# A change to a kernel

A Trainium2 kernel in raw Bass. Each change is traced through the code before it is run; then its result is given, and at the end why.

## The inputs

From the reference program:

~~~python
D_MODEL = 1024
BATCH = 1
SEQ = 512
DEPTH = 1
N_HEADS = 8
HEAD_DIM = D_MODEL // (2 * N_HEADS)
V_DIM = 2 * HEAD_DIM
ATT_QK_WIDTH = N_HEADS * 2 * HEAD_DIM
ATT_V_WIDTH = N_HEADS * V_DIM
ROPE_DIM = HEAD_DIM // 4
ROPE_THETA = 500000.0
Q_BLOCK = 128
POOL_WINDOWS = (2, 4, 8, 16)
N_POOL_GROUPS = 4
POOL_GROUP_IN = 128
POOL_WIDTH = N_POOL_GROUPS * POOL_GROUP_IN
POOL_GROUP_OUT = D_MODEL // N_POOL_GROUPS
N_BRANCHES = 2
D_FF = 4 * D_MODEL
IN_WIDTH = 2 * ATT_QK_WIDTH + ATT_V_WIDTH + POOL_WIDTH + N_BRANCHES * D_MODEL
RMS_EPS = 1e-6
SB_HEADS = 8
SB_HEAD_DIM = 64
SB_WIDTH = SB_HEADS * SB_HEAD_DIM
CONV_WIDTH = D_MODEL // 2
CONV_K = 3
MEM_LEN = 256
MEM_HEADS = 4
MEM_HEAD_DIM = D_MODEL // MEM_HEADS
FFN_HIDDEN = -(-8 * D_MODEL // (3 * 256)) * 256
EPS = 1e-6
IN_SPLITS = (SB_WIDTH, SB_WIDTH, SB_WIDTH, CONV_WIDTH, CONV_WIDTH, CONV_WIDTH, D_MODEL, D_MODEL)
IN_WIDTH_2 = sum(IN_SPLITS)
_drawn_inputs = setup_inputs
def setup_inputs(seed=0):
    out = dict(first_inputs(seed))
    for name, value in second_inputs(seed + 1).items():
        if name != "x":
            out[name + "_2"] = value
    return out
def setup_inputs(seed=0):
    import zlib
    import numpy as np
    out = dict(_drawn_inputs(seed))
    spreads = {}
    factors = {'lam_k1': 3.373,
     'lam_q2': 3.578,
     'subln_g': 5.017,
     'norm_mem_q_2': 8.0,
     'norm_mem_kv_2': 7.405,
     'norm_ffn_2': 8.0}
    for name, (base, spread) in spreads.items():
        noise = np.random.default_rng([zlib.crc32(name.encode()), seed]).standard_normal(out[name].shape)
        drawn = base * np.exp(spread * noise) if base else spread * noise
        out[name] = __import__('jax').numpy.asarray(drawn.astype(out[name].dtype))
    for name, factor in factors.items():
        out[name] = (out[name] * factor).astype(out[name].dtype)
    return out
~~~

## The kernel

This version passes the check below. Parts that the changes do not touch are left out, as marked.

~~~python
import math
from contextlib import ExitStack
import numpy as np
import concourse.bass as bass
from concourse import mybir
F32 = mybir.dt.float32
F32R = mybir.dt.float32r
I32 = mybir.dt.int32
ALU = mybir.AluOpType
ACT = mybir.ActivationFunctionType
AX = mybir.AxisListType.X
P = 128
S = 512
D = 1024
EPS = 1e-6
HEAD = 64
NEG = -1.0e30
LAM_INIT = 0.8 - 0.6 * math.exp(-0.3 * 0)
SUB = 1.0 - LAM_INIT
POOL_W = (2, 4, 8, 16)
TWO_PI = 2.0 * math.pi
C1 = 6.28125
C2 = float(np.float32(int((TWO_PI - C1) * 2 ** 20)) / 2 ** 20)
C3 = float(TWO_PI - C1 - C2)
MAGIC = 12582912.0
PI = 3.1415925
MEM = 256
MSC = 1.0 / math.sqrt(256)
SHUF = [j + 8 if j % 16 < 8 else j - 8 for j in range(32)]
G_ATTN, G_MLP, G_FIN, G_MIX, G_MQ, G_MKV, G_FFN, G_OUT, G_PS, G_SUB, G_CONV = 0, 8, 16, 24, 32, 40, 48, 56, 64, 72, 73
N_GAIN = 85
K_ID, K_MA, K_MB, K_CNT, K_F, K_SGN = 0, 128, 640, 768, 798, 799
N_CONST = 800
N_CNT = 30
ROT = slice(48, 80)
NRAW, NW = 3, 3
TABLES = {ACT.Exp: ("exp_and_others", "natural_log_exp_and_others"), ACT.Tanh: ("exp_and_others",),
          ACT.Ln: ("natural_log_exp_and_others",), ACT.Sigmoid: ("sigmoid_and_others",), ACT.Sin: ("trig_and_small",),
          ACT.Silu: ("silu_and_others",)}
ORDER_A = ("q0 k0 q1 k1 q2 k2 q3 k3 u0 a0 b0 q4 k4 q5 k5 w0 u1 a1 b1 q6 k6 q7 k7 w1 a2 b2 u2 a3 b3 a4 u3 w2 b4 a5 b5 "
           "a6 w3 b6 a7 b7")
NAMES_A = {"q": "q", "k": "k", "a": "g0", "b": "g1", "u": "pool", "w": "wp"}
HEADS_A = [(NAMES_A[word[0]], int(word[1])) for word in ORDER_A.split()]
FIRST_A, WAIT_A, PACE_A, BACKLOG = 6, 2, 7, 6
SPARE = -1
FREED_BY = {2: 0, 3: 1, 4: 2, 5: 3, 7: 4}
GROUPS = ((0, 1), (2,), (3,))
RUNS_A = ((0, (2, 1)), (3, (3, 0)))
TURNS_A = ((4, (2,)), (7, (1, 0)), (9, (3,)))
TURNS_LAST = ((4, (2,)), (7, (1, 0, 3)))
PLACE_A = (2, 1, 3, 0)
ISSUE_A = {2: ((0, 1, 0), (1, 2, 0), (0, 1, 1), (1, 2, 1), (0, 1, 2), (1, 2, 2), (0, 2, 0), (1, 1, 0), (0, 2, 1), (1, 1, 1),
               (0, 2, 2), (1, 1, 2)),
           3: ((0, 0, 0), (1, 3, 0), (0, 0, 1), (0, 0, 2), (1, 3, 1), (0, 3, 0), (1, 3, 2), (0, 3, 1), (1, 0, 0), (0, 3, 2),
               (1, 0, 1), (1, 0, 2))}
STAGES_B = (("fail_b", 1), ("weights_b", 2), ("turn_b", 4), ("wt_b", 5))
CLOSING_B = (("pv_b", 6), ("out_b", 7))
PACE_B = 3
ORDER_B = "q0 k0 u0 q1 k1 c0 g0 u1 c1 q2 k2 g1 q3 k3 u2 c2 g2 u3 c3 g3"
NAMES_B = {"q": "qb", "k": "kb", "u": "ub", "c": "gc", "g": "gb"}
# ... lines 61 to 66 stand in the diff
SLOTS, AHEAD = 10, 6
SUM_AT, ADDED, EARLY = (0, 1, 2, 5), 1, 7
PLACES = (0, 3, 1, 2, 0, 2, 0, 1)
HALF_S = S // 2
LAST_DOWN = ((0, 2), (1, 2), (0, 3), (1, 3), *((n, q) for n in range(2, 8) for q in (2, 3)))
MID, MID_FIRST, MID_PAIRS = 100, 4, 12
AHEAD_M = 6
RAW_MLP = {("up", 0): (0, 1, 2, 0, 1, 2, 0, 1), ("dn", 0): (2, 0, 1, 2, 0, 2, 0, 1), ("dn", 8): PLACES, ("dn", 16): (0, 3, 0, 0, 2, 1, 0, 2),
           ("dn", 24): (1, 2, 2, 1, 0, 2, 1, 0)}
FIRST = 288
PARTS = (slice(0, FIRST), slice(FIRST, S))
WIDTHS = (FIRST, S - FIRST)
ADDS = (("mlp", 7), ("c1", 7), ("c2", 7), *(("attn", k) for k in range(1, 8)))
ROWS = 2
def plan():
    u = [("va0", 0, 512), ("va", (0, 0), 512)]
    u += [("va", (h, kp), 1024) for h in range(2) for kp in range(4) if (h, kp) != (0, 0)]
    for kind, i in HEADS_A:
        u.append((kind, i, 256 if kind == "wp" else 1024))
    u += [("wo", n, 1024) for n in range(8)]
    def up(q):
        return [("up", 8 * q + n, 1024) for n in range(8)]
    def down(q):
        return [("dn", 8 * q + n, 1024) for n in range(8)]
    def sevens(p0, p1):
        return [("su", (p, j), S) for p in range(p0, p1) for j in range(7)]
    u += up(0) + down(0) + sevens(MID_FIRST, 12) + down(1) + sevens(12, 16)
    u += [("dn", 8 * q + n, 1024) for n, q in LAST_DOWN]
    u += [("vb", (0, kp), 1024) for kp in range(4)]
    u += [(name, p, 1024) for name, p in PAIRS_B]
    for n in range(2):
        u += [("sa", n, 1024), ("sb", n, 1024), ("bb", n, 512)]
    u += [("ba", n, 512) for n in range(2)]
    for n in range(2, 8):
        u += [("sa", n, 1024), ("sb", n, 1024), ("bb", n, 512), ("ba", n, 512)]
    u += [("mx", n, 1024) for n in range(8)]
    u += [("km", n, 1024) for n in range(8)]
    u += [("vm", (0, kp), 1024) for kp in range(4)]
    u += [("qm", n, 1024) for n in range(8)]
    u += [("vm", (1, kp), 1024) for kp in range(4)]
    u += [("om", n, 1024) for n in range(8)]
    return u
def tail():
    def plain(name, n, width):
        return [(name, n, 0, S), (name, n, 1, width - S)]
    t = []
    for f in range(DIRECT):
        t += plain("fg", f, 1024) + plain("fu", f, 1024)
    t += [("st", f, j, S) for f in range(DIRECT, 16) for j in range(7)]
    for n in range(8):
        t += plain("f0", n, 1024)
    t += [("st", f, j, S) for f in range(16, 22) for j in range(7)]
    for n in range(8):
        t += plain("f1", n, 1024)
    for n in range(8):
        t += plain("f2", n, 768)
    return t
class Places:
    def __init__(self, units):
        self.slot, self.free_after, self.third, self.nth, self.loads = [], [], [], [], []
        self.pair_nth, self.last_in_slot, self.last_in_third, self.count = {}, {}, {}, [0] * (NRAW + 1)
        wide, half, cycle, raw = 0, 0, (), 0
        third_of = {(name, i + n): t for (name, i), row in RAW_MLP.items() for n, t in enumerate(row)}
        self.plain_held, self.pair_held = [0] * (NRAW + 1), [0, 0]
        for v, (name, i, width) in enumerate(units):
            if name == "su":
                if units[v - 1][0] != "su":
                    half, cycle = 0, (0, 1, 2, 3, *(4 + 2 * ((wide + n // 2) % NW) + n % 2 for n in range(6)))
                keys = (cycle[half % SLOTS],)
                half += 1
                if units[v + 1][0] != "su":
# ... lines 138 to 141 left out
            self.slot.append(keys[0])
            self.free_after.append(max(self.last_in_slot.get(k, -1) for k in keys))
            for k in keys:
                self.last_in_slot[k] = v
            if name == "su":
                self.third.append(None)
                self.nth.append(None)
                if i[1] == 0:
                    self.seven_loads(v, i[0])
            else:
# ... lines 152 to 154 left out
                self.third.append(third)
                self.nth.append(self.count[third])
                self.loads.append(("unit", v, third, max(self.plain_held[third], self.pairs_over(third))))
# ... lines 158 to 162 left out
    def seven_loads(self, v, p):
# ... lines 164 to 167 left out
        self.loads.append(("b22", key, None, max(behind, self.plain_held[2])))
        self.loads.append(("pair", key, side, max(behind, self.plain_held[side])))
# ... lines 170 to 172 left out
class Order:
# ... lines 174 to 187 left out
    def put(self, *step):
        assert step[0] != "diff_hi" or step[1] == 0 or ("wp", step[1] - 1, 1) in self.emitted
        self.steps.append(step)
        self.emitted.add(step)
    def chain(self, n, *steps):
        self.later(n, "chain", list(steps))
    def one_of_chains(self):
        if self.chains:
            steps = self.chains.pop(0)
            self.put(*steps.pop(0))
            if steps:
                self.chains.append(steps)
# ... lines 200 to 207 left out
    def later(self, n, *step, first=False):
        at = self.jobs.setdefault(self.clock + n, [])
        at.insert(0 if first else len(at), step)
    def tick(self):
        self.clock += 1
        for step in self.jobs.pop(self.clock - 1, ()):
            if step[0] == "chain":
                self.chains.append(step[1])
# ... lines 216 to 223 left out
    def tail_loads(self):
        out, held, n_plain, last_pair = [], {}, 0, 0
        for q, (name, n, part, _) in enumerate(self.items):
            if name == "st" and part == 0:
# ... lines 228 to 235 left out
                else:
                    out.append(("sums", n, 2, behind))
                out.append(("b22", n, 2, behind_2))
                out.append(("pair", n, side, max(behind, held.get(side, 0))))
# ... lines 240 to 243 left out
            elif name != "st" and part == 0:
# ... lines 245 to 248 left out
                out.append((name, n, third, max(held.get(third, 0), last_pair if third == 2 else 0)))
# ... lines 250 to 346 left out
    def bank(self, step):
        self.freed_by.append(step)
# ... lines 349 to 365 left out
            if beside > 0:
                self.until("mix_y", 2 * beside - 1)
                self.until("sum_a", 2 * beside - 1)
            self.pool_product(beside, 1)
        self.split_to(u, NW)
        self.settle_units(self.split)
        self.put("mm", u, g, 1)
    def pool_product(self, i, j):
        self.put("wp", i, j)
        self.put("wp_out", i, j)
    def sums_soon(self):
        return any(step[0] == "ss_a" for n in range(2) for step in self.jobs.get(self.clock + n, ()))
    def v_gemm(self, name, half, n_tok, between, ahead=(NW,) * 4):
        for kp in range(4):
            self.tick()
            if (name, half, kp) == ("va", 0, 0):
                u = self.take("va0", 0)
                self.put("v_first", u)
            u = self.take(name, (half, kp), ahead[kp])
            for m in range(n_tok):
                self.put("vmm", u, m)
                for step in between.get((kp, m), ()):
                    self.put(*step)
    def build(self):
        self.put("ones")
        for k in range(8):
            self.put("x0", k)
            if k == 0:
                self.put("gains")
            if k < NRAW:
                self.load()
        for k in range(8):
            self.put("xsplit", 0, k)
            if k in (0, 1, 2, 5, 7):
                self.split_one()
            if k == 0:
                self.put("x_first_lo")
            if k == 1:
                self.put("consts")
            if k >= 2:
                self.put("sq", "attn", k - 2)
            if k >= 4:
                self.put("add", "attn", k - 3)
        self.put("lam_prod")
        self.put("half_gains")
        for k in (6, 7):
            self.put("add", "attn", k - 1)
            self.put("sq", "attn", k)
            if k == 6:
                self.split_one()
        self.put("add", "attn", 7)
        self.put("acc_hi", "attn")
        self.put("acc_lo", "attn")
        self.v_gemm("va", 0, 4, {(3, 0): [("lam",)], (3, 2): [("norm", "attn")]}, ahead=(NW, NW, NW, NW - 1))
        between = {(0, 1): [("cols", "attn"), *(("vev", "va", 0, m) for m in range(4))]}
        for k in range(9):
            at = between.setdefault((1 + k // 4, k % 4), [])
            if k < 8:
                at.append(("x_mul", k))
            if k > 0:
                at.append(("x_lo", k - 1))
        self.v_gemm("va", 1, 4, between, ahead=(NW - 1, NW, NW, NW))
        for n, tick in enumerate((0, 1, 3)):
            self.later(tick, "angles", n)
        self.later(5, "sines")
        for m in range(4):
            self.later(2 + m, "vev", "va", 1, m)
        self.heads_a()
        self.close_a()
        self.mlp()
        self.block_b()
# ... lines 437 to 443 stand in the diff
                self.later(o + at, "run_a", h, run[0])
                for i in run:
                    self.later(o + at, "scores_a", h, i)
                for kind, n in (("exp_a", 1), ("weights_a", 2)):
                    for i in run:
                        self.later(o + at + n, kind, h, i)
            for at, turn in TURNS_A if h < 7 else TURNS_LAST:
                for n, kind in enumerate(("turn_a", "wt_a")):
                    for i in turn:
# ... lines 453 to 460 stand in the diff
    def rotate(self, p):
        if p > 0:
            self.later(1, "rot_in", p)
        if p == 0:
            for n, kind in ((2, "rot_raw"), (2, "rot_shuf"), (3, "rot_sin"), (3, "rot_add"), (4, "rot_hi"), (3, "rot_lo"),
                            (3, "rot_out"), (4, "rot_back")):
                self.later(n, kind, p)
        else:
            kinds = ("rot_raw", "rot_shuf", "rot_sin", "rot_add", "rot_hi", "rot_lo", "rot_out")
            for n, kind in enumerate(kinds):
                self.later(2 + n, kind, p)
    def heads_a(self):
        done, gated = {}, {}
        for n, (kind, i) in enumerate(HEADS_A):
            if n == FIRST_A:
                done = self.attention_a(self.clock + WAIT_A)
            if kind in ("q", "k"):
                w = int(kind == "k")
                self.gemm(kind, i, ("qk", i, w))
                self.later(0, "qk", i, w)
                if i == 1:
                    for j in ((0, 1), (2, 3))[w]:
                        self.later(1, "rot_first", j)
                if i % 2 == 1 and w == 1:
                    self.rotate(i // 2)
            elif kind == "g0":
                if i in FREED_BY:
                    self.until("mix_y", FREED_BY[i])
                    self.until("sum_lo", FREED_BY[i])
                self.gemm(kind, i, ("gate", i, 0))
                self.later(0, "gate", i, 0)
            elif kind == "g1":
                if i > 0:
                    self.until("mix_y", i - 1)
                self.gemm(kind, i, ("gate", i, 1))
                self.later(0, "gate", i, 1)
                gated[i] = self.clock
                if ("wp", i // 2, 1) in self.emitted:
                    self.chain(1, ("mix_y", i))
                    self.merge_a(i, max(done[i] + 1, self.clock + 2))
            elif kind == "pool":
                if i > 0:
                    self.until("diff_lo", i - 1)
                self.gemm("pool", i, ("pool_in", i))
                self.later(0, "pool_in", i)
                self.chain(1, *(("win", i, j) for j in range(i + 1)), ("diff", i), ("diff_hi", i), ("diff_lo", i))
            else:
                self.until("diff_lo", i)
                if i > 0:
                    self.until("mix_y", 2 * i - 2)
                    self.until("sum_a", 2 * i - 2)
                while self.sums_soon():
                    self.tick()
                self.beside = i
                for h in (2 * i, 2 * i + 1):
                    if h in gated:
                        self.chain(2 + h % 2, ("mix_y", h))
                        self.merge_a(h, max(done[h] + 1, self.clock + 4))
    def residual(self, name, i, n, step):
        self.gemm(name, i, step)
        self.put(*step)
    def close_a(self):
        self.put("x1", 1)
        for n in range(3):
            step = ("residual", "wo", n)
            g = self.bank(step) if n < 2 else SPARE
            self.tick()
            u = self.unit_of[step] = self.take("wo", n, NW - n)
            self.put("part", u, g, 0, 4)
            self.tick()
            self.put("part", u, g, 4, 6)
        self.until("sum_lo", 6)
        self.put("x1", 0)
        self.drain()
        for k in range(2, 8):
            self.put("x1", k)
        for n in range(8):
            step = ("residual", "wo", n)
            if n < 3:
                self.put("part", self.unit_of[step], self.turn_of.get(step, SPARE), 6, 8)
                self.put(*step)
                self.split_one()
            else:
                self.residual("wo", n, n, step)
            self.put("xsplit", 1, n)
            self.put("sq", "mlp", n)
        self.put("add", "mlp", 7)
        self.put("acc_hi", "mlp")
        self.put("acc_lo", "mlp")
    def up(self, f):
        self.gemm("up", f, ("up", f))
    def down(self, q):
        for n in range(8):
            self.residual("dn", 8 * q + n, n, ("residual", "dn", 8 * q + n))
    def down_both(self):
        for n, q in LAST_DOWN:
            step = ("residual", "dn", 24 + n)
            g = self.bank(step) if q == 2 else self.turn_of[step]
            self.tick()
            u = self.unit_of[step] = self.take("dn", 8 * q + n)
            self.put("mm", u, g, 0)
            self.tick()
            self.split_to(u, NW)
            self.settle_units(self.split)
            self.put("mm", u, g, 1)
            if q == 2:
                continue
            self.put(*step)
            self.put("sq", "c1", n)
# ... lines 570 to 579 stand in the diff
            for n, kinds in enumerate((("h",), ("a_hi", "s13"), ("s2", "s4"), ("a_lo", "s_hi"), ("s_lo",))):
                for kind in kinds:
                    self.later(start + 5 * kt + n, kind, section, kt)
    def up_out(self, f):
        self.put("up", f)
        self.later(0, "up_hi", f)
        self.later(1, "up_lo", f, first=True)
    def seven_up(self, p):
        f = MID + p
        for j in range(7):
            self.tick()
            if j == 0:
                for n, kind in ((3, "one_out"), (3, "w_less"), (3, "v_less"), (4, "c22"), (5, "c11"), (6, "c12"), (6, "relu_b"),
                                (7, "c21"), (7, "square_b"), (7, "relu_a"), (8, "hi_b"), (8, "square_a"), (9, "lo_b"),
                                (9, "hi_a"), (10, "lo_a")):
                    self.later(n, kind, f)
            self.put("seventh", f, j, self.take("su", (p, j)))
    def mlp(self):
        self.up(0)
        self.put("norm", "mlp")
        self.up_out(0)
        self.prepare_sums(0, 1)
        for f in range(1, 8):
            self.up(f)
            self.up_out(f)
        self.down(0)
        for p in range(MID_FIRST, 12):
            self.seven_up(p)
        self.down(1)
        for p in range(12, 16):
            self.seven_up(p)
        self.down_both()
    def attention_b(self, start):
        for t in range(12):
            p, g = t // 3, t % 3
            o = start + t * PACE_B - self.clock
            self.later(o, "scores_b", p, g)
            for kind, n in STAGES_B:
                self.later(o + n, kind, p, g)
            if g == 2:
# ... lines 620 to 626 stand in the diff
                at.append(("xn_mul", k))
            if k > 0:
                at.append(("xn_lo", k - 1))
        between[2, 3].append(("cols", "mix"))
        self.v_gemm("vb", 0, 4, between)
        for m in range(4):
            self.later((1, 1, 3, 3)[m], "vev", "vb", 0, m)
        self.later(4, "norm2b")
        for k in range(8):
            self.later(8 + 3 * k, "scale_x", k)
        self.put("mask_b")
        evac = {"qb": ("qk_b", 0), "kb": ("qk_b", 1), "ub": ("conv_u",), "gc": ("conv_g",), "gb": ("conv_y",)}
        for name, p in PAIRS_B:
            step = (evac[name][0], p, *evac[name][1:])
            self.gemm(name, p, step)
            self.later(0, *step)
            if name in ("qb", "kb"):
                self.later(0, "stack", p, int(name == "kb"))
            if (name, p) == ("kb", 0):
                self.attention_b(self.clock + 5)
            elif name == "gc":
                self.later(1, "taps", p)
            elif name == "gb":
                self.later(1, "conv_split", p)
        def gates(n):
            for w in range(2):
                self.gemm(("sa", "sb")[w], n, ("gate_b", n, w))
                self.later(0, "gate_b", n, w)
        def branch(n, w):
            self.gemm(("ba", "bb")[w], n, ("branch", n, w))
            self.put("branch", n, w)
        for n in range(2):
            gates(n)
            branch(n, 1)
        self.drain()
        for n in range(2):
            branch(n, 0)
            self.put("merge_b", n)
        self.put("mem_load")
        for k in range(8):
            self.later(4 + k, "sq", "mem", k)
            self.later(20 + k, "mem_split", k)
        self.later(17, "norm", "mem")
        for n in range(2, 8):
            gates(n)
            branch(n, 1)
            branch(n, 0)
            self.put("merge_b", n)
        self.drain()
    def memory(self):
        for n in range(8):
            self.residual("mx", n, n, ("residual", "mx", n))
            self.put("xsplit", 3, n)
            self.put("sq", "mq", n)
        for n in range(8):
            self.gemm("km", n, ("km", n))
            self.put("km", n)
            if n == 3:
                self.put("acc_hi", "mq")
                self.put("acc_lo", "mq")
            elif n == 4:
                self.put("norm", "mq")
            elif n == 5:
                self.put("newton", "mq")
        self.v_gemm("vm", 0, 2, {})
        for m in range(2):
            self.put("vev", "vm", 0, m)
        for h in range(4):
            for c in (2 * h, 2 * h + 1):
                self.gemm("qm", c, ("qm", c))
# ... lines 697 to 720 left out
        for n in range(8):
# ... lines 722 to 728 left out
            self.put("sq", "ffn", n)
# ... lines 730 to 740 left out
    def pair(self, f):
        self.plain("fg", f, ("fg", f))
        if f == 0:
            self.put("acc_hi", "ffn")
            self.put("acc_lo", "ffn")
# ... lines 746 to 767 left out
    def ffn(self):
# ... lines 769 to 780 left out
        for n in range(HALVED):
            self.residuals("f2", (n,))
            self.put("sq", "fin", n)
# ... lines 784 to 803 left out
        n, at = 0, {}
# ... lines 805 to 810 left out
        prev, at = None, {}
# ... lines 812 to 816 left out
def program(nc, a, out):
    order = Order()
    steps, units, unit_of, turn_of, freed_by = order.steps, order.units, order.unit_of, order.turn_of, order.freed_by
    tally, before = order.tally, order.before
# ... lines 821 to 825 left out
    with ctx:
# ... lines 827 to 957 left out
        def sq_tiles(name):
            v = {"c1": 7, "c2": 6}.get(name)
            return (QK[:, 0, 7, :], QK[:, 1, 7, :]) if v is None else (Vh[:, v, :], Vl[:, v, :])
        STAT = {"attn": (F[:, 0, :], (F[:, 1, :], F[:, 2, :], T[:, 3, :], T[:, 4, :])), "mlp": (F[:, 0, :], (F[:, 1, :], F[:, 2, :])),
                "c1": (F[:, 0, :], (F[:, 1, :], T[:, 3, :])), "c2": (T[:, 0, :], (T[:, 1, :], T[:, 2, :])),
# ... lines 963 to 985 left out
        sq_done, acc_done = sem("sq_done"), sem("acc_done")
        SQN = tally("sq")
        ACC = tally("sq", but=[("sq", n, 0) for n in STAT])
        sq_hi, sq_lo = sem("sq_hi"), sem("sq_lo")
        SQH = tally("acc_hi")
# ... lines 991 to 993 left out
        NRM = tally("norm", "norm2", "norm2b", "norm_half")
        SUM, n = {}, 0
        for step in steps:
            if step[0] in ("norm", "norm2", "norm_half"):
                n += 1 + (step[0] == "norm2")
# ... lines 999 to 1119 left out
        def _(e):
            cst = a["cst"]
            for step in steps:
# ... lines 1123 to 1179 left out
                elif kind == "stack":
# ... lines 1181 to 1183 left out
                    c0, c1 = slice(0, HEAD), slice(HEAD, P)
                    e.wait_ge(qkb_hi, QKB["qk_b", p, w])
                    e.wait_ge(g_empty, EMPTY["qk_b", p, w])
                    if w == 0:
                        e.dma_start(q[0][c0].bitcast(F32), QKh[c0, s, :].bitcast(F32)).then_inc(d_qs, 16)
                        e.dma_start(q[0][c1].bitcast(F32), QKl[c0, s, :].bitcast(F32)).then_inc(d_qs, 16)
                        e.dma_start(q[1][c0].bitcast(F32), QKh[c1, s, :].bitcast(F32)).then_inc(d_qs, 16)
                        e.dma_start(q[1][c1].bitcast(F32), QKl[c1, s, :].bitcast(F32)).then_inc(d_qs, 16)
                    else:
                        e.dma_start(kh[1][c0].bitcast(F32), QKh[c1, s, :].bitcast(F32)).then_inc(d_ks, 16)
                        e.dma_start(kl[1][c0].bitcast(F32), QKl[c1, s, :].bitcast(F32)).then_inc(d_ks, 16)
                        e.dma_start(kh[1][c1].bitcast(F32), QKh[c1, s, :].bitcast(F32)).then_inc(d_ks, 16)
                        e.dma_start(kl[1][c1].bitcast(F32), QKl[c1, s, :].bitcast(F32)).then_inc(d_ks, 16)
                        e.wait_ge(d_ks, BEFORE[d_ks.name] + 64 * (p + 1))
                        e.dma_start(kh[0][c1].bitcast(F32), QKh[c0, s, :].bitcast(F32)).then_inc(d_ks0, 16)
                        e.dma_start(kl[0][c1].bitcast(F32), QKl[c0, s, :].bitcast(F32)).then_inc(d_ks0, 16)
# ... lines 1200 to 1251 left out
        def _(e):
# ... lines 1253 to 1368 left out
            for step in steps:
# ... lines 1370 to 1534 left out
                elif kind == "norm":
# ... lines 1536 to 1538 left out
                    if ("acc_hi", arg[0]) in SQH:
                        e.wait_ge(sq_hi, SQH["acc_hi", arg[0]])
                        mm(norm_bank(arg[0]), ONE[:, :], sq_tiles(arg[0])[0], start=True)
                        e.wait_ge(sq_lo, SQH["acc_hi", arg[0]])
                        mm(norm_bank(arg[0]), ONE[:, :], sq_tiles(arg[0])[1], stop=True).then_inc(sum_done, 1)
                    else:
                        e.wait_ge(acc_done, ACC["sq", arg[0], 7])
                        e.matmul(norm_bank(arg[0])[:, 0:n], ONEF, acc, start=True, stop=True).then_inc(sum_done, 1)
                elif kind == "norm2":
                    e.wait_ge(seven_dve, SEVEN_DVE["c12", MID + 15])
                    for name, bank in (("c1", M[:, :]), ("c2", O[:, :])):
                        h, l = sq_tiles(name)
                        e.wait_ge(sq_hi, SQH["acc_hi", name])
                        mm(bank, ONE[:, :], h, start=True)
                        e.wait_ge(sq_lo, SQH["acc_hi", name])
                        mm(bank, ONE[:, :], l, stop=True).then_inc(sum_done, 1)
                elif kind == "cols":
# ... lines 1556 to 1558 left out
                    else:
                        e.wait_ge(r_done, NRM["norm2",])
# ... lines 1561 to 1677 left out
                elif kind == "pv_b":
                    p = arg[0]
                    for c, bank in enumerate((O, M)):
                        if p > 0:
                            e.wait_ge(ob_lo, 2 * p - 1 + c)
                        elif c == 0:
                            e.wait_ge(v_lo, VEV["vev", "vb", 0, 3])
                            e.wait_ge(ms_done, NRM["norm2",])
# ... lines 1686 to 1747 left out
        def _(e):
# ... lines 1749 to 1762 left out
            for step in steps:
# ... lines 1764 to 1815 left out
                elif kind == "sq":
# ... lines 1817 to 1821 left out
                    elif name == "c1":
                        e.wait_ge(g_empty, EMPTY["residual", "dn", 24 + k])
                    elif name == "c2":
# ... lines 1825 to 1829 left out
                    if k == 0:
                        if name == "mlp":
                            e.wait_ge(pd_lo, 4)
                        elif name in ("c1", "c2"):
# ... lines 1834 to 1842 left out
                    if k > len(sqs):
                        e.wait_ge(acc_done, ACC["sq", name, k - len(sqs)])
# ... lines 1845 to 1854 left out
                elif kind == "norm2":
# ... lines 1856 to 1914 left out
                elif kind == "pool_in":
                    g = arg[0]
                    if g == 0:
                        e.wait_ge(r_done, NRM["norm", "attn"])
                        e.wait_ge(acc_done, ACC["sq", "attn", 7])
# ... lines 1920 to 1973 left out
                elif kind == "acc_hi":
                    e.wait_ge(acc_done, ACC["sq", arg[0], 7])
# ... lines 1976 to 2216 left out
                elif kind == "sq_half":
# ... lines 2218 to 2222 left out
                    elif half == 0:
                        e.wait_ge(acc_done, ACC["sq", "fin", n - 2])
                    e.activation(F[:, 1 + n % 2, hs], X[:, n, hs], ACT.Square).then_inc(fh_sq, 1)
                elif kind == "scaled":
# ... lines 2227 to 2230 left out
                    if n < HALVED:
                        e.wait_ge(sq_done, SQN["sq", "fin", n])
# ... lines 2233 to 2237 left out
                    e.wait_ge(sum_done, SUM[step])
                    e.activation(RB[:, hs], M[:, hs], ACT.Ln, bias=EPSC, scale=P / D).then_inc(ln_done, 1)
                    e.wait_ge(ln_done, NRM[step])
                    e.activation(RB[:, hs], RB[:, hs], ACT.Exp, scale=-0.5).then_inc(r_exp, 1)
        @block.gpsimd
        def _(e):
            for step in steps:
                kind, arg = step[0], step[1:]
                if kind == "sq" and arg[1] > 0 and arg not in ADDS:
                    acc, sqs = STAT[arg[0]]
                    e.wait_ge(sq_done, SQN[step])
                    if arg[1] > 1:
                        e.wait_ge(acc_done, ACC["sq", arg[0], arg[1] - 1])
                    e.tensor_tensor(acc, acc, sqs[arg[1] % 2], ALU.add).then_inc(acc_done, 1)
                elif kind == "rot_shuf":
                    p = arg[0]
                    if p == 0:
                        e.wait_ge(sin_done, 1)
                    e.wait_ge(r_shuf, p + 1)
                    e.tensor_tensor(T[:, 0, :], T[:, 0, :], COS, ALU.mult).then_inc(r_cos, 1)
                elif kind == "fetch_add":
                    f = arg[0]
                    b, n, nth = b_tiles(f), added_at(f), TURN7[f] // 2
                    for tile, loaded, landed, added, more in (
                            ("t1", d_b11[f % 2], X_LOAD + 16, t1_added[n], slice(0, S)),
                            ("t3", d_b12[f % 2], X_LOAD + 16 * (nth + 1), t3_added[n], slice(S, 2 * S))):
                        e.wait_ge(loaded, landed)
                        for r in (slice(0, P // 2), slice(P // 2, P)):
                            e.dma_start(b[tile][r, :], a["fu"][f][r, more], accum_op=ALU.add).then_inc(added, 16)
                elif kind == "sq_half" and arg[0] < 7:
                    n, half = arg
                    hs = PARTS[half]
                    e.wait_ge(fh_sq, HALF[step])
                    if n > HALVED:
                        e.wait_ge(fh_acc, ACCH["sq_half", n - 1, half])
                    elif half == 0:
                        e.wait_ge(acc_done, ACC["sq", "fin", n - 1])
                    e.tensor_tensor(F[:, 0, hs], F[:, 0, hs], F[:, 1 + n % 2, hs], ALU.add).then_inc(fh_acc, 1)
        @block.vector
        def _(e):
            def lo(dst, src, hi, scale=None):
                if scale is None:
                    return e.tensor_tensor(dst, src, hi.bitcast(F32), ALU.subtract)
                return e.scalar_tensor_tensor(dst, src, scale, hi.bitcast(F32), ALU.mult, ALU.subtract)
            n_root = [0]
            def refine(ms, r, tmp):
                n_root[0] += 1
                e.wait_ge(r_exp, n_root[0])
                e.tensor_tensor(tmp, r, r, ALU.mult).then_inc(r_sq, 1)
                e.wait_ge(r_sq, 2 * n_root[0] - 1)
                e.scalar_tensor_tensor(tmp, tmp, -0.5, ms, ALU.mult, ALU.mult).then_inc(r_sq, 1)
                e.wait_ge(r_sq, 2 * n_root[0])
                e.scalar_tensor_tensor(r, tmp, 1.5, r, ALU.add, ALU.mult).then_inc(r_done, 1)
            n_win = 0
            for step in steps:
                kind, arg = step[0], step[1:]
                if kind in ("split", "plain_lo"):
                    v = arg[0]
                    c = units[v][2]
                    e.wait_ge(w_hi, v + 1)
                    wh, wl = w_tile(v)
                    lo(wl, raw_tile(places.third[v])[:, 0:c], wh).then_inc(w_lo, 1)
                elif kind == "split_lo":
                    v = arg[0]
                    p, j = units[v][1]
                    e.wait_ge(w_hi, v + 1)
                    wh, wl = w_tile(v)
                    lo(wl, b_tiles(MID + p)[SEVEN[j]], wh).then_inc(w_lo, 1)
                elif kind == "ones":
                    e.memset(ONEF, 1.0).then_inc(ones_set, 1)
                elif kind == "add":
                    acc, sqs = STAT[arg[0]]
                    e.wait_ge(sq_done, SQN[("sq",) + arg])
                    if arg[1] > 1:
                        e.wait_ge(acc_done, ACC["sq", arg[0], arg[1] - 1])
                    e.tensor_tensor(acc, acc, sqs[arg[1] % len(sqs)], ALU.add).then_inc(acc_done, 1)
                elif kind == "xsplit" and arg == (0, 0):
                    e.wait_ge(d_gain, 16)
                    e.wait_ge(d_x[0], 16)
                    e.tensor_scalar(MGh[:, 0, :], X[:, 0, :], gain(G_ATTN, 0), None, ALU.mult).then_inc(x_first, 1)
                elif kind == "x_first_lo":
                    e.wait_ge(x_first, 1)
                    lo(MGl[:, 0, :], X[:, 0, :], MGh[:, 0, :], gain(G_ATTN, 0)).then_inc(x_lo, 1)
                elif kind == "xsplit":
                    st, k = arg
                    e.wait_ge(x_hi, XSH[step])
                    h_, l_ = {0: (MGh, MGl), 2: (QKh, QKl)}.get(st, (XGh, XGl))
                    lo(l_[:, k, :], X[:, k, :], h_[:, k, :], gain(GAINS[st], k)).then_inc(x_lo, 1)
                elif kind == "half_gains":
                    e.memset(EPSC, P * EPS).then_inc(eps_set, 1)
                    e.wait_ge(d_gain, 16)
                    c = G_SUB
                    e.tensor_scalar(GN[:, c:c + 1], GN[:, c:c + 1], 0.5 * SUB * math.sqrt(P), None, ALU.mult).then_inc(
                        half_gain, 1)
                    c = G_PS
                    e.tensor_scalar(GN[:, c:c + 8], GN[:, c:c + 8], 0.5, None, ALU.mult).then_inc(half_gain, 1)
                    c = G_OUT
                    e.tensor_scalar(GN[:, c:c + 8], GN[:, c:c + 8], math.sqrt(P), None, ALU.mult).then_inc(half_gain, 1)
                elif kind == "x_mul":
                    k = arg[0]
                    if k == 0:
                        e.wait_ge(r_done, NRM["norm", "attn"])
                        e.wait_ge(sq_done, SQN["sq", "attn", 7])
                        e.wait_ge(x_lo, XS["xsplit", 0, 7])
                    e.scalar_tensor_tensor(X[:, k, :], X[:, k, :], gain(G_ATTN, k), RB[:, :], ALU.mult,
                                           ALU.mult).then_inc(xn_mul, 1)
                elif kind == "x_lo":
                    k = arg[0]
                    e.wait_ge(xn_hi, k + 1)
                    lo(XGl[:, k, :], X[:, k, :], XGh[:, k, :]).then_inc(xn_lo, 1)
                elif kind == "xn_mul":
                    k = arg[0]
                    if k == 0:
                        e.wait_ge(r_done, NRM["norm2",])
                    elif k >= 2:
                        e.wait_ge(xn_lo, 7 + k)
                    e.scalar_tensor_tensor(F[:, k % 2, :], X[:, k, :], gain(G_MIX, k), RB[:, :], ALU.mult,
                                           ALU.mult).then_inc(xn_mul, 1)
                elif kind == "xn_lo":
                    k = arg[0]
                    e.wait_ge(xn_hi, 9 + k)
                    lo(XGl[:, k, :], F[:, k % 2, :], XGh[:, k, :]).then_inc(xn_lo, 1)
                elif kind == "sq_lo":
                    h = arg[0]
                    e.wait_ge(oq_hi, OQH["sq_a", h])
                    lo(MGl[:, h, :], head_of(h), MGh[:, h, :]).then_inc(oq_lo, 1)
                elif kind == "acc_lo":
                    e.wait_ge(sq_hi, SQH["acc_hi", arg[0]])
                    lo(sq_tiles(arg[0])[1], STAT[arg[0]][0], sq_tiles(arg[0])[0]).then_inc(sq_lo, 1)
                elif kind == "norm":
                    r, ms, tmp = NORM[arg[0]]
                    n = MEM if arg[0] == "mem" else S
                    r, ms, tmp = r[:, 0:n], ms[:, 0:n], tmp[:, 0:n]
                    if arg[0] == "mlp":
                        e.wait_ge(turned, TURN["turn_a", 7, 3])
                    e.wait_ge(sum_done, SUM[step])
                    e.tensor_scalar(ms, norm_bank(arg[0])[:, 0:n], 1.0 / D, EPS, ALU.mult, ALU.add).then_inc(ms_done, 1)
                    if arg[0] != "mq":
                        refine(ms, r, tmp)
                elif kind == "newton":
                    r, ms, tmp = NORM[arg[0]]
                    e.wait_ge(ms_done, NRM["norm", arg[0]])
                    refine(ms, r, tmp)
                elif kind == "mean":
                    hs = PARTS[arg[0]]
                    e.wait_ge(ln_done, NRM["norm_half", arg[0]])
                    e.tensor_scalar(T[:, 6, hs], M[:, hs], P / D, P * EPS, ALU.mult, ALU.add).then_inc(ms_done, 1)
                elif kind == "refine":
                    hs = PARTS[arg[0]]
                    e.wait_ge(ms_done, NRM["norm_half", arg[0]])
                    refine(T[:, 6, hs], RB[:, hs], T[:, 7, hs])
                elif kind == "norm2":
                    e.wait_ge(w_hi, unit("su", (15, 6)))
                    e.wait_ge(sum_done, SUM[step] - 1)
                    e.tensor_scalar(T[:, 6, :], M[:, :], EPS / D, EPS * EPS, ALU.mult, ALU.add).then_inc(n2_step, 1)
                    e.wait_ge(sum_done, SUM[step])
                    e.wait_ge(n2_step, 1)
                    e.scalar_tensor_tensor(T[:, 4, :], O[:, :], 1.0 / D, T[:, 6, :], ALU.mult, ALU.add).then_inc(ms_done, 1)
                    refine(T[:, 4, :], RB[:, :], T[:, 5, :])
                elif kind == "norm2b":
                    e.wait_ge(r_done, NRM["norm2",])
# ... lines 2399 to 2406 left out
                elif kind == "lam":
                    e.wait_ge(lam_exp, 1)
                    e.scalar_tensor_tensor(NLAM, SM[:, 5:6], -LAM_INIT, SM[:, 4:5], ALU.add,
# ... lines 2410 to 2419 left out
                elif kind == "angles" and arg[0] == 0:
# ... lines 2421 to 2428 left out
                    e.tensor_scalar(A1, A1, MAGIC, None, ALU.add).then_inc(rot_step, 1)
                    e.wait_ge(rot_step, 4)
                    e.tensor_scalar(A1, A1, MAGIC, None, ALU.subtract).then_inc(rot_step, 1)
                elif kind == "angles" and arg[0] == 1:
                    for j, c in enumerate((C1, C2, C3)):
                        e.wait_ge(rot_step, 5 + j)
                        e.scalar_tensor_tensor(A0, A1, -c, A0, ALU.mult, ALU.add).then_inc(rot_step, 1)
                elif kind == "angles":
# ... lines 2437 to 2439 left out
                    e.tensor_tensor(A2, A2, A0, ALU.add).then_inc(rot_step, 1)
                    e.wait_ge(rot_step, 10)
                    e.tensor_scalar(A2, A2, math.pi / 2, None, ALU.add).then_inc(rot_step, 1)
# ... lines 2443 to 2451 left out
                elif kind == "rot_raw":
                    p = arg[0]
                    e.wait_ge(d_rin, 64 * (p + 1))
                    e.tensor_tensor(T[:, 0, :], T[:, 0, :], T[:, 1, :], ALU.add).then_inc(r_raw, 1)
# ... lines 2456 to 2467 left out
                elif kind == "rot_add":
# ... lines 2469 to 2471 left out
                    e.tensor_tensor(T[:, 0, :], T[:, 0, :], T[:, 2, :], ALU.add).then_inc(r_sum, 1)
# ... lines 2473 to 2476 left out
                elif kind == "win":
# ... lines 2478 to 2485 left out
                    e.tensor_tensor(F[:, dst, w:S], F[:, src, w:S], F[:, src, 0:S - w], ALU.add).then_inc(win_step, 1)
# ... lines 2487 to 2505 left out
                elif kind == "scores_a":
# ... lines 2507 to 2512 left out
                    for c in range(2):
# ... lines 2514 to 2519 left out
                        e.tensor_tensor_reduce(weight_of(i, c), scores_of(i, c), MSK[:, S - n:S], -1.0, 3.0e38, ALU.add,
                                               ALU.min, NM[:, j:j + 1]).then_inc(sa_max, 1)
                elif kind == "weights_a":
# ... lines 2523 to 2532 left out
                    e.scalar_tensor_tensor(w_, w_, RL[:, j:j + 1], p_, ALU.mult, ALU.add).then_inc(wa_done, 1)
# ... lines 2534 to 2547 left out
                elif kind == "mix_o":
# ... lines 2549 to 2552 left out
                    e.scalar_tensor_tensor(m, m, 1.0, head_of(h), ALU.add, ALU.mult).then_inc(mr_first, 1)
                elif kind == "mix_y":
# ... lines 2555 to 2558 left out
                    e.scalar_tensor_tensor(pooled(h), y, 1.0, pooled(h), ALU.add, ALU.mult).then_inc(y_gated, 1)
                elif kind == "sum_a":
# ... lines 2561 to 2564 left out
                    e.tensor_tensor(m, m, pooled(h), ALU.add).then_inc(mr_done, 1)
# ... lines 2566 to 2569 left out
                elif kind == "residual":
# ... lines 2571 to 2581 left out
                    e.tensor_tensor(X[:, n, :], X[:, n, :], bank, ALU.add).then_inc(g_empty, 1)
# ... lines 2583 to 2621 left out
                elif kind == "taps":
# ... lines 2623 to 2625 left out
                    e.scalar_tensor_tensor(c[:, 1:S], v[:, 0:S - 1], conv_tap(p, 1), c[:, 1:S], ALU.mult,
                                           ALU.add).then_inc(c_taps, 1)
                    e.wait_ge(c_taps, 2 * p + 1)
                    e.scalar_tensor_tensor(c[:, 2:S], v[:, 0:S - 2], conv_tap(p, 0), c[:, 2:S], ALU.mult,
                                           ALU.add).then_inc(c_taps, 1)
# ... lines 2631 to 2639 left out
                elif kind == "scores_b":
# ... lines 2641 to 2651 left out
                    e.tensor_tensor(dg, dg, mask, ALU.add).then_inc(sb_masked, 1)
# ... lines 2653 to 2687 left out
                elif kind == "merge_b":
# ... lines 2689 to 2691 left out
                    e.tensor_tensor(u0, u0, u1, ALU.add).then_inc(mb_sum, 1)
# ... lines 2693 to 2782 left out
                elif kind == "tile_sum":
# ... lines 2784 to 2793 left out
                    if i == 0:
# ... lines 2795 to 2801 left out
                        e.tensor_tensor(b["t1"], b["b11"], b["t3"], ALU.add).then_inc(t_sum, 1)
                    elif i == 1:
# ... lines 2804 to 2808 left out
                        e.tensor_tensor(b["t2"], b["t1"], b["b22"], ALU.add).then_inc(t_sum, 1)
                    elif i == 2:
                        e.wait_ge(t_sum, SUMMED["tile_sum", f, 1])
                        e.tensor_tensor(b["t3"], b["t3"], b["b22"], ALU.add).then_inc(t_sum, 1)
                    else:
# ... lines 2814 to 2816 left out
                        e.tensor_tensor(b["t4"], b["t2"], b["b21"], ALU.add).then_inc(t_sum, 1)
# ... lines 2818 to 2834 left out
                elif kind == "s2":
                    section, kt = arg
                    e.wait_ge(prep_dve, PREP_DVE["s13", section, kt])
                    e.tensor_tensor(SUMS[:, 1, :], SUMS[:, 0, :], halves_of(kt)[0][:, 0:HALF_S], ALU.add).then_inc(prep_dve, 1)
# ... lines 2839 to 2913 left out
                elif kind == "res_half":
# ... lines 2915 to 2920 left out
                    e.tensor_tensor(X[:, n, hs], X[:, n, hs], G[:, turn_of[step] % 2, 0:WIDTHS[half]],
                                    ALU.add).then_inc(g_empty, 1)
# ... lines 2923 to 3004 left out
~~~

## The check

Each version is built for the chip and then run in the instruction-level simulator with its race detector on. The run must end, and the outputs must be finite and agree with the reference within bounds. A version can fail by a data race, a semaphore race, a deadlock, NaN or inf, wrong values, a read of memory that it has not written, or a refusal by the build. The simulator fills memory that was never written with NaN and refuses most reads of bytes that still belong to an earlier tile. The race detector takes semaphore waits and drains, with what follows from them, as order. Queue order serves between TensorE's matmuls and transposes, except in the row-tile case below; on another engine it does not order a compute instruction's write after an earlier compute instruction's read, whatever the distance. It also counts as data races, when nothing orders them, two engines on one PSUM bank and 32-partition quadrant, reads included; two matmuls from different row tiles of one tiling mode into one bank and quadrant; and two Pool instructions in which different Q7 cores both read or both write the same 16 partitions, the cores being counted from each operand's start partition. A wait on an engine's compute instruction covers its earlier compute instructions. Most reads of SBUF or PSUM bytes last written under another tensor's name are refused, padding included.

## Change 1, to the kernel above

~~~diff
--- before.py
+++ after.py
@@ -61,6 +61,7 @@
 PAIRS_B = [(NAMES_B[word[0]], int(word[1])) for word in ORDER_B.split()]
 CLOSING_A = (("pv_a", 11), ("sq_a", 12), ("sq_lo", 13), ("ss_a", 14), ("rs_a", 15), ("op_a", 16))
 CLOSING_LAST = (("pv_a", 9), ("sq_a", 10), ("sq_lo", 10), ("ss_a", 11), ("rs_a", 12), ("op_a", 13))
+SOONER_A = (1, 3)
 WARM = 10
 HALVED = 4
 DIRECT = 6
@@ -437,7 +438,7 @@
         self.memory()
         self.ffn()
     def attention_a(self, start):
-        done = {}
+        done, sooner = {}, []
         for h in range(8):
             o = start + h * PACE_A - self.clock
             for at, run in RUNS_A:
@@ -453,8 +454,13 @@
                         self.later(o + at + n, kind, h, i)
             closing = CLOSING_A if h < 7 else CLOSING_LAST
             for kind, n in closing:
-                self.later(o + n - ((kind, h) == ("sq_lo", 6)), kind, h)
+                if kind == "sq_lo" and h in SOONER_A:
+                    sooner.append((o + n - 1, h))
+                else:
+                    self.later(o + n - ((kind, h) == ("sq_lo", 6)), kind, h)
             done[h] = self.clock + o + closing[-1][1]
+        for n, h in sooner:
+            self.later(n, "sq_lo", h)
         return done
     def merge_a(self, h, at):
         self.chain(at - self.clock, ("mix_o", h), ("sum_a", h), ("sum_hi", h), ("sum_lo", h))
@@ -570,10 +576,9 @@
             self.put("final_a", n)
             self.put("sq", "c2", n)
             if n == 7:
-                for name in ("c1", "c2"):
-                    self.put("add", name, 7)
-                    self.put("acc_hi", name)
-                    self.put("acc_lo", name)
+                for kind, at in (("add", (7,)), ("acc_hi", ()), ("acc_lo", ())):
+                    for name in ("c1", "c2"):
+                        self.put(kind, name, *at)
             self.put("xsplit", 2, n)
     def prepare_sums(self, section, start):
         for kt in range(4):
@@ -620,7 +625,7 @@
                 for kind, n in CLOSING_B:
                     self.later(o + n, kind, p)
     def block_b(self):
-        between = {(1, 0): [("norm2",)]}
+        between = {(0, 3): [("norm2",)]}
         for k in range(9):
             at = between.setdefault((1 + k // 4, k % 4), [])
             if k < 8:
~~~

### Trace

1. Hunks in order.
 - `SOONER_A = (1, 3)` is a new constant.
 - `attention_a` gets a list `sooner`.
 - Its closing loop moves `sq_lo` of heads 1 and 3 from o+13 to o+12, appended after the whole head loop. It touches `MGl[:, h, :]`, `oq_hi` and `oq_lo`.
 - `down_both` at n == 7 regroups the closing steps of c1 and c2 from name-major to kind-major. It touches the accumulators `F[:, 0, :]` and `T[:, 0, :]`, the tiles of `sq_tiles`, and `acc_done`, `sq_hi`, `sq_lo`.
 - `block_b` moves `norm2` from between-key (1, 0) to (0, 3). It touches banks M and O, `RB`, T rows 4 to 6, and `sum_done`, `ms_done`, `r_done`.

2. `sq_lo` on the Vector queue: does it now come before its producer? It waits `e.wait_ge(oq_hi, OQH["sq_a", h])`. For h = 1 the offset is start + 7, so `sq_a` sits at start + 19 and `sq_lo` moves from start + 20 to start + 19. Within a tick, `later` appends. `sq_a` of head 1 is queued while h = 1 is handled, and the `sooner` entry only after h = 7, so it stands behind `sq_a` in the step list. `self.clock` does not move inside `attention_a`, so the relative n stays right.

3. Does the count on `oq_lo` keep head order? `sq_lo` ticks relative to start are h0 13, h1 19, h2 27, h3 33, h4 41, with h6 at 54 and h7 at 59. They stay ascending. The reader `ss_a` is at o+14, after them all. In tick start+19 head 2 also has `weights_a` for run (3, 0) (14+3+2) and `wt_a` (14+4+1). `sq_lo` follows these on the queue and waits only for the Scalar engine's earlier step. `head_of(h)` and `MGh[:, h, :]` are produced no later than `sq_a`, whose body is left out. Nothing printed breaks here.

4. `down_both`, list of steps. For q == 3 the loop emits `sq c1 n`, `final_a n`, `sq c2 n`, for n = 0..7 in turn. `ACC = tally("sq", but=...)` counts every `sq` with k > 0. With base B before c1, the values are c1,1 = B+1, c2,1 = B+2, ..., c1,6 = B+11, c2,6 = B+12, c1,7 = B+13, c2,7 = B+14.

5. Who increments `acc_done`? `ADDS` holds ("c1", 7) and ("c2", 7), so Pool's branch `arg not in ADDS` performs k = 1..6 of both, and Vector's `add` performs k = 7 of both. Two queues raise one semaphore, so which increment a count stands for depends on order between them.

6. Old order on Vector: add c1 7, acc_lo c1, add c2 7, acc_lo c2. The first waits `ACC["sq", "c1", 6]` = B+11. Pool's increments are in queue order and Vector has none yet, so B+11 can only mean c1,6 done. Scalar's `acc_hi` c1 waits B+13. At that point the only available increments are Pool's twelve and c1,7, so c2,6 is included. `acc_lo` c1 waits `sq_hi`, which follows, and only then add c2 7 runs. Pool's c2,6 was therefore proven complete through that chain.

7. New order on Vector: add c1 7, add c2 7, then the two `acc_lo`. Add c1 7 still waits B+11 and then increments. Add c2 7 waits `ACC["sq", "c2", 6]` = B+12. After B+11 two increments can come next: Pool's c2,6 and Vector's c1,7. If c1,7 lands first, the count is B+12 while Pool's c2,6 may still be writing `T[:, 0, :]`. The wait can be met by either.

8. Does another wait order Pool's c2,6 before Vector's add c1 7 or c2 7? Add c1 7 waits `sq_done` for `sq c1 7`. On Scalar that step waits `ACC[name, k - len(sqs)]`, with two tiles, so c1,5 = B+9. `sq c2 7` waits c2,5 = B+10. Neither covers B+12. `sq_done` is a Scalar increment and says nothing of Pool's c2,6. The two tiles alternate: c2,6 reads `T[:, 1, :]` and c2,7 reads `T[:, 2, :]`, so no reuse wait links them. The unprinted parts of the `sq` body (lines 1825 to 1842) could hold more, but the printed k == 0 branch is not for k = 7. No printed line orders the two.

9. Consequence: add c2 7 reads and writes `T[:, 0, :]`, the same bytes Pool's c2,6 writes. If the wait is met by c1,7, those two accesses are unordered as well. In time Pool likely finishes first, since a whole down GEMM lies between n = 6 and n = 7, so the values would probably be right; the race remains by order alone.

10. `acc_hi` c1 waits B+13: it could now be met by c1,7 and c2,7 without c2,6. That still includes c1,7, yet the ambiguity is of the same sort. `acc_hi` c2 waits B+14, which needs all of them. `sq_hi` and `sq_lo` follow tally order c1 then c2 as before.

11. `norm2` at (0, 3): it is put after the fourth `vmm` of kp = 0 and ahead of the take for kp = 1. Its TensorE waits `sq_hi`, `sq_lo` and `SEVEN_DVE["c12", MID + 15]` name steps that lie in `mlp`, emitted earlier. Vector's `w_hi` wait on unit ("su", (15, 6)) is also earlier. `xn_mul` 0 stays at (1, 0), after it, and waits `NRM["norm2",]`. No cycle is seen. Bank choice for the `vb` product is left out.

12. Weighing: the moved `sq_lo` and `norm2` close as far as printed. The regrouped adds lose the chain that proved c2,6 complete, so the B+12 wait can be met by Pool's c2,6 or Vector's c1,7 on every schedule's ordering graph. The forecast is a semaphore race on `acc_done`, with a data race on `T[:, 0, :]` as the close second name for the same fault.

Verdict before the run: it fails with a semaphore race (chance of passing: 7 in 100).

### Result

The version failed with a semaphore race.

~~~text
SemaphoreRace: DVE (I-16719) waits for semaphore $134 acc_done >= 26, which can be met by Pool (I-14730) (incremented it to 26) and also by DVE (I-16716) (incremented it to 27): on hardware the wait may pass after either.
~~~

## Trying a fix

Step 7 found it: `acc_done >= 26` is the wait of add c2 7; Pool's c2,6 makes 26, Vector's c1,7 makes 27, unordered. A repair must put c2,6 before c1,7. Waiting there also protects `acc_hi` c1's wait for 27 and keeps the regrouping.

~~~diff
--- before.py
+++ after.py
@@ -2315,5 +2315,6 @@
                     e.wait_ge(sq_done, SQN[("sq",) + arg])
                     if arg[1] > 1:
-                        e.wait_ge(acc_done, ACC["sq", arg[0], arg[1] - 1])
+                        last = "c2" if arg == ("c1", 7) else arg[0]
+                        e.wait_ge(acc_done, ACC["sq", last, arg[1] - 1])
                     e.tensor_tensor(acc, acc, sqs[arg[1] % len(sqs)], ALU.add).then_inc(acc_done, 1)
                 elif kind == "xsplit" and arg == (0, 0):
~~~

Before c1,7 only Pool can raise the count from 25 to 26, so the new wait proves c2,6 done; 27 and 28 then come from Vector in queue order. Pool's c2,6 needs nothing from the later adds, so no cycle forms, and no total changes. The remaining risk is a second fault in the moved `norm2` or `sq_lo`, whose bank and buffer waits are partly left out. Chance of passing: 85 in 100.

The patched version passed the check.

The run confirms that making c1,7 wait for Pool's c2,6 removes the race; nothing was run on a chip. The patch cures the fault: 26, 27 and 28 are now reached in one order. It gives up only the overlap of c1,7 with Pool's c2,6 and keeps the regrouping. The moved `norm2` and `sq_lo` passed with it, but no run tested them alone. The try's "A repair must put c2,6 before c1,7" was too strong. By the count, add c2 7 could wait for 27 instead of 26: before c2,7 that value needs both c2,6 and c1,7, in either order, and `acc_hi` c1's wait for 27 would then be safe too. That repair was not run.

## Why change 1 failed

Where every increment is by 1, as on `acc_done`, an increment that a wait did not count must be ordered after the wait, or after the increments that the wait counted. The wait for 26 counted Pool's c2,6 and not Vector's c1,7, which stands before the wait on the Vector queue and had no order after c2,6. Formerly add c2 7 followed acc_lo c1, whose `sq_hi` comes from an acc_hi that waited for all twelve Pool steps.

A chip could be harmed: the Trainium skill's architecture page calls unsynchronised access by two engines a real hazard, and both steps rewrite `T[:, 0, :]`. Wrong sums on a chip were not shown.

The trace in hindsight. Step 7 decided it, after the tally of step 4 and the old chain of step 6.

One false detail, in step 3: "The reader `ss_a` is at o+14, after them all". For head 7 `CLOSING_LAST` has ("ss_a", 11), one tick after its `sq_lo` at 10, so the order per head still holds.

Step 8 left open unprinted waits in `sq`; the message settles that none excludes the second increment. Step 10's second doubt, acc_hi c1 at 27, goes with the repair, because neither c1,7 nor c2,7 can now precede c2,6. The same holds for the data race of step 9, which the message does not name. Steps 3 and 11 rested on left-out bodies; the patched version keeps those two moves and passed.

To carry over. When steps that raise one semaphore from two engines are regrouped, recount for each wait which sets of increments can reach its value, and look for a removed intermediate step that had proved the other engine's increment complete.
